# Semaphore accounting for the modulation-row jobs (PE to ScalarE to VectorE) ahead of the pool and recurrent projections

A Trainium2 kernel in raw Bass, reviewed for correctness before it was run.

## The reference

~~~python
import jax, jax.numpy as jnp
from jax import lax
import numpy as np
D_MODEL = 1024
BATCH = 1
SEQ = 256
DEPTH = 1
CTX_LEN = 256
GRID_W = 64
D_RNN = 1024
RNN_HEADS = 4
RNN_HEAD_DIM = D_RNN // RNN_HEADS
CONV_W = 4
LRU_C = 8.0
D_POOL = 1024
POOL_WINDOWS = (2, 4, 8, 16)
POOL_GROUP = D_POOL // len(POOL_WINDOWS)
IN_COLS = 2 * D_RNN + D_POOL + 2 * D_MODEL
N_EXPERTS = 32
TOP_K = 4
D_FF = 1024
SWIGLU_LIMIT = 7.0
SWIGLU_ALPHA = 1.702
EPS = 1e-6
kernel_name = 'hybrid_rglru_pool_moe_block'
def rmsnorm(x, g):
    xf = x.astype(jnp.float32)
    y = xf * lax.rsqrt(jnp.mean(xf * xf, axis=-1, keepdims=True) + EPS)
    return (y * g.astype(jnp.float32)).astype(x.dtype)
def modulate(u, shift, scale):
    return u * (1 + scale) + shift
def dwconv_centred(x, w, b):
    left = CONV_W // 2
    y = lax.conv_general_dilated(x, w[:, None, :], window_strides=(1,),
                                 padding=[(left, CONV_W - 1 - left)],
                                 dimension_numbers=('NWC', 'WIO', 'NWC'),
                                 feature_group_count=x.shape[-1])
    return y + b
def lru_coeffs(xc, wa, ba, wx, bx, lam):
    bsz, t = xc.shape[:2]
    xh = xc.reshape(bsz, t, RNN_HEADS, RNN_HEAD_DIM)
    r = jax.nn.sigmoid(jnp.einsum('bthi,hij->bthj', xh, wa).reshape(bsz, t, D_RNN) + ba)
    i = jax.nn.sigmoid(jnp.einsum('bthi,hij->bthj', xh, wx).reshape(bsz, t, D_RNN) + bx)
    log_a = -LRU_C * r.astype(jnp.float32) * jax.nn.softplus(-lam.astype(jnp.float32))
    a = jnp.exp(log_a)
    mult = jnp.sqrt(-jnp.expm1(2.0 * log_a))
    b = mult * (i * xc).astype(jnp.float32)
    return a, b
def _combine(left, right):
    a_l, b_l = left
    a_r, b_r = right
    return a_l * a_r, a_r * b_l + b_r
def linear_scan(a, b, h0):
    if h0 is not None:
        b = b.at[:, 0].add(a[:, 0] * h0)
    _, h = lax.associative_scan(_combine, (a, b), axis=1)
    return h
def recurrent_states(x_rnn, conv_w, conv_b, wa, ba, wx, bx, lam, h0_f, h0_b):
    xc = dwconv_centred(x_rnn, conv_w, conv_b)
    a_f, b_f = lru_coeffs(xc, wa[0], ba[0], wx[0], bx[0], lam[0])
    a_b, b_b = lru_coeffs(xc, wa[1], ba[1], wx[1], bx[1], lam[1])
    h_f = linear_scan(a_f, b_f, h0_f)
    h_b = jnp.flip(linear_scan(jnp.flip(a_b, 1), jnp.flip(b_b, 1), h0_b), 1)
    return h_f, h_b
def pool_mixer(xp, n_rows, w_grp, scale):
    bsz, t, _ = xp.shape
    line = t // n_rows
    xf = xp.reshape(bsz, n_rows, line, D_POOL).astype(jnp.float32)
    cs = jnp.pad(jnp.cumsum(xf, axis=2), ((0, 0), (0, 0), (1, 0), (0, 0)))
    pos = jnp.arange(line)
    diffs = []
    for gi, w in enumerate(POOL_WINDOWS):
        lo = jnp.clip(pos - w // 2, 0, line)
        hi = jnp.clip(pos + w - w // 2, 0, line)
        seg = cs[..., gi * POOL_GROUP:(gi + 1) * POOL_GROUP]
        mean = (jnp.take(seg, hi, axis=2) - jnp.take(seg, lo, axis=2)) / (hi - lo).astype(jnp.float32)[:, None]
        diffs.append(mean - xf[..., gi * POOL_GROUP:(gi + 1) * POOL_GROUP])
    d = jnp.stack(diffs, axis=-2).astype(xp.dtype)
    y = jnp.einsum('brlgi,gij->brlgj', d, w_grp)
    return y.reshape(bsz, t, D_POOL) * scale
def mixer(u, n_rows, h0_f, h0_b, w_in, conv_w, conv_b, wa, ba, wx, bx, lam,
          pool_w, pool_scale, w_rnn_proj, w_pool_proj, w_out):
    proj = u @ w_in
    x_rnn, g_rnn, x_pool, m_rnn, m_pool = jnp.split(
        proj, [D_RNN, 2 * D_RNN, 2 * D_RNN + D_POOL, 2 * D_RNN + D_POOL + D_MODEL], axis=-1)
    h_f, h_b = recurrent_states(x_rnn, conv_w, conv_b, wa, ba, wx, bx, lam, h0_f, h0_b)
    y_rnn = (h_f + h_b).astype(u.dtype) * jax.nn.gelu(g_rnn)
    y_pool = pool_mixer(x_pool, n_rows, pool_w, pool_scale)
    merged = jax.nn.sigmoid(m_rnn) * (y_rnn @ w_rnn_proj) + jax.nn.sigmoid(m_pool) * (y_pool @ w_pool_proj)
    return merged @ w_out, h_f, h_b
def moe(h, w_r, b_r, w1, b1, w2, b2):
    logits = (h @ w_r + b_r).astype(jnp.float32)
    top_v, top_i = lax.top_k(logits, TOP_K)
    top_w = jax.nn.softmax(top_v, axis=-1)
    comb = jnp.einsum('nk,nke->ne', top_w, jax.nn.one_hot(top_i, N_EXPERTS, dtype=jnp.float32)).astype(h.dtype)
    out = jnp.zeros_like(h)
    for e in range(N_EXPERTS):
        z = h @ w1[e] + b1[e]
        glu = jnp.minimum(z[:, :D_FF], SWIGLU_LIMIT)
        lin = jnp.clip(z[:, D_FF:], -SWIGLU_LIMIT, SWIGLU_LIMIT)
        act = glu * jax.nn.sigmoid(SWIGLU_ALPHA * glu) * (lin + 1)
        out = out + comb[:, e:e + 1] * (act @ w2[e] + b2[e])
    return out
def setup_inputs(seed: int = 0) -> dict:
    key = jax.random.key(seed)
    ks = iter(jax.random.split(key, 40))
    f32 = jnp.float32
    L = DEPTH
    def nrm(shape, scale):
        return jax.random.normal(next(ks), shape, f32) * scale
    def gain(shape):
        return 1.0 + 0.05 * jax.random.normal(next(ks), shape, f32)
    u = jax.random.uniform(next(ks), (L, 2, D_RNN), f32, minval=0.9, maxval=0.999)
    a0 = u ** (1.0 / LRU_C)
    lam = jnp.log(a0) - jnp.log1p(-a0)
    return {
        'x': nrm((BATCH, SEQ, D_MODEL), 1.0),
        'c': nrm((BATCH, D_MODEL), 1.0),
        'ctx': nrm((BATCH, CTX_LEN, D_MODEL), 1.0),
        'c_ctx': nrm((D_MODEL,), 1.0),
        'w_mod': nrm((L, D_MODEL, 6 * D_MODEL), 0.5 * D_MODEL ** -0.5),
        'b_mod': nrm((L, 6 * D_MODEL), 0.02),
        'norm_pre_mix': gain((L, D_MODEL)),
        'norm_post_mix': gain((L, D_MODEL)),
        'norm_pre_ffn': gain((L, D_MODEL)),
        'norm_post_ffn': gain((L, D_MODEL)),
        'w_in': nrm((L, D_MODEL, IN_COLS), D_MODEL ** -0.5),
        'conv_w': nrm((L, CONV_W, D_RNN), CONV_W ** -0.5),
        'conv_b': nrm((L, D_RNN), 0.02),
        'lru_wa': nrm((L, 2, RNN_HEADS, RNN_HEAD_DIM, RNN_HEAD_DIM), RNN_HEAD_DIM ** -0.5),
        'lru_ba': nrm((L, 2, D_RNN), 0.02),
        'lru_wx': nrm((L, 2, RNN_HEADS, RNN_HEAD_DIM, RNN_HEAD_DIM), RNN_HEAD_DIM ** -0.5),
        'lru_bx': nrm((L, 2, D_RNN), 0.02),
        'lru_lambda': lam,
        'pool_w': nrm((L, len(POOL_WINDOWS), POOL_GROUP, POOL_GROUP), POOL_GROUP ** -0.5),
        'pool_scale': 1.0 + 0.1 * jax.random.normal(next(ks), (L, D_POOL), f32),
        'w_rnn_proj': nrm((L, D_RNN, D_MODEL), D_RNN ** -0.5),
        'w_pool_proj': nrm((L, D_POOL, D_MODEL), D_POOL ** -0.5),
        'w_out': nrm((L, D_MODEL, D_MODEL), D_MODEL ** -0.5),
        'router_w': nrm((L, D_MODEL, N_EXPERTS), D_MODEL ** -0.5),
        'router_b': nrm((L, N_EXPERTS), 0.01),
        'exp_w1': nrm((L, N_EXPERTS, D_MODEL, 2 * D_FF), D_MODEL ** -0.5),
        'exp_b1': nrm((L, N_EXPERTS, 2 * D_FF), 0.02),
        'exp_w2': nrm((L, N_EXPERTS, D_FF, D_MODEL), D_FF ** -0.5),
        'exp_b2': nrm((L, N_EXPERTS, D_MODEL), 0.02),
    }
def reference(x, c, ctx, c_ctx, w_mod, b_mod, norm_pre_mix, norm_post_mix, norm_pre_ffn,
              norm_post_ffn, w_in, conv_w, conv_b, lru_wa, lru_ba, lru_wx, lru_bx, lru_lambda,
              pool_w, pool_scale, w_rnn_proj, w_pool_proj, w_out, router_w, router_b,
              exp_w1, exp_b1, exp_w2, exp_b2):
    bsz, seq, d = x.shape
    rows = seq // GRID_W
    for l in range(DEPTH):
        last = l == DEPTH - 1
        mod_lat = (jax.nn.silu(c) @ w_mod[l] + b_mod[l])[:, None, :]
        mod_ctx = jax.nn.silu(c_ctx) @ w_mod[l] + b_mod[l]
        sh1, sc1, g1, sh2, sc2, g2 = jnp.split(mod_lat, 6, axis=-1)
        csh1, csc1, cg1, csh2, csc2, cg2 = jnp.split(mod_ctx, 6, axis=-1)
        mix_w = (w_in[l], conv_w[l], conv_b[l], lru_wa[l], lru_ba[l], lru_wx[l], lru_bx[l],
                 lru_lambda[l], pool_w[l], pool_scale[l], w_rnn_proj[l], w_pool_proj[l], w_out[l])
        u_ctx = modulate(rmsnorm(ctx, norm_pre_mix[l]), csh1, csc1)
        if last:
            hc_f, hc_b = recurrent_states(u_ctx @ w_in[l][:, :D_RNN], conv_w[l], conv_b[l],
                                          lru_wa[l], lru_ba[l], lru_wx[l], lru_bx[l],
                                          lru_lambda[l], None, None)
        else:
            m_ctx, hc_f, hc_b = mixer(u_ctx, 1, None, None, *mix_w)
        u_lat = modulate(rmsnorm(x, norm_pre_mix[l]), sh1, sc1)
        m_lat, _, _ = mixer(u_lat, rows, hc_f[:, -1], hc_b[:, 0], *mix_w)
        x = x + g1 * rmsnorm(m_lat, norm_post_mix[l])
        if not last:
            ctx = ctx + cg1 * rmsnorm(m_ctx, norm_post_mix[l])
        moe_w = (router_w[l], router_b[l], exp_w1[l], exp_b1[l], exp_w2[l], exp_b2[l])
        v_lat = modulate(rmsnorm(x, norm_pre_ffn[l]), sh2, sc2).reshape(-1, d)
        if last:
            f_lat = moe(v_lat, *moe_w).reshape(bsz, seq, d)
        else:
            v_ctx = modulate(rmsnorm(ctx, norm_pre_ffn[l]), csh2, csc2).reshape(-1, d)
            f_all = moe(jnp.concatenate([v_lat, v_ctx], axis=0), *moe_w)
            f_lat = f_all[:bsz * seq].reshape(bsz, seq, d)
            f_ctx = f_all[bsz * seq:].reshape(ctx.shape)
            ctx = ctx + cg2 * rmsnorm(f_ctx, norm_post_ffn[l])
        x = x + g2 * rmsnorm(f_lat, norm_post_ffn[l])
    return x
_drawn_inputs = setup_inputs
def setup_inputs(seed=0):
    import zlib
    import numpy as np
    out = dict(_drawn_inputs(seed))
    spreads = {}
    factors = {'norm_post_ffn': 4.13, 'lru_ba': 8.0, 'lru_bx': 8.0, 'exp_b1': 8.0, 'exp_b2': 8.0}
    for name, (base, spread) in spreads.items():
        noise = np.random.default_rng([zlib.crc32(name.encode()), seed]).standard_normal(out[name].shape)
        drawn = base * np.exp(spread * noise) if base else spread * noise
        out[name] = __import__('jax').numpy.asarray(drawn.astype(out[name].dtype))
    for name, factor in factors.items():
        out[name] = (out[name] * factor).astype(out[name].dtype)
    return out
~~~

## The kernel before

This version deadlocked:

~~~text
DeadlockException: Deadlock detected!
simulate(): machine quiescent with 23 timeline(s) still parked — deadlock:
  core 0 I-1129: parked on SemWait { wait: SyncWait { sync_type: semaphore, id: 127, ant_name: Some("w_used"), wait_mode: sem_ge_imm, wait_value: Some(1), wait_reg: None }, receive_overhead_ns: 35 }
  core 0 I-1131: parked on DeviceAcquire { device: Engine { engine: Pool, component: WAIT_STAGE }, role: OTHER, parts: DeviceParts { mask: 65535, mode: 0 } }
  core 0 I-1133: parked on DeviceAcquire { device: Engine { engine: Pool, component: WAIT_STAGE }, role: OTHER, parts: DeviceParts { mask: 65535, mode: 0 } }
  core 0 I-1135: parked on DeviceAcquire { device: Engine { engine: Pool, component: WAIT_STAGE }, role: OTHER, parts: DeviceParts { mask: 65535, mode: 0 } }
  core 0 I-1137: parked on DeviceAcquire { device: Engine { engine: Pool, component: WAIT_STAGE }, role: OTHER, parts: DeviceParts { mask: 65535, mode: 0 } }
  core 0 I-1139: parked on DeviceAcquire { device: Engine { engine: Pool, component: WAIT_STAGE }, role: OTHER, parts: DeviceParts { mask: 65535, mode: 0 } }
  core 0 I-1141: parked on DeviceAcquire { device: Engine { engine: Pool, component: WAIT_STAGE }, role: OTHER, parts: DeviceParts { mask: 65535, mode: 0 } }
  core 0 I-1143: parked on DeviceAcquire { device: Engine { engine: Pool, component: WAIT_STAGE }, role: OTHER, parts: DeviceParts { mask: 65535, mode: 0 } }
[cut]
~~~

Parts that the change does not touch are left out, as marked.

~~~python
from contextlib import ExitStack
import numpy as np
import concourse.bass as bass
from concourse import mybir
F32 = mybir.dt.float32
I32 = mybir.dt.int32
U32 = mybir.dt.uint32
ALU = mybir.AluOpType
ACT = mybir.ActivationFunctionType
AX = mybir.AxisListType
ds = bass.ds
P = 128
D = 1024
KT = D // P
SEQ = 256
CTX = 256
TOK = CTX + SEQ
TT = SEQ // P
HEADS = 4
ROW = 64
ROWS = SEQ // ROW
PAD = 8
PROW = ROW + 2 * PAD
CONV = 4
E = 32
TOPK = 4
SLOTS = 64
MORE = 16
ITEMS = E + MORE
EPS = 1e-6
LIMIT = 7.0
ALPHA = 1.702
CHUNK = 256
CW = KT * CHUNK
BANK = 512
CPI = 12
HALF = 512
LAST = (E - 1) * CPI
NSLOT = 18
ACC, TMP, WIN, M2, UT, XC, ROWS_AT = 0, 3, 7, 9, 13, 15, 17
RING_SLOTS = [2, 10, 11, 12]
RING = len(RING_SLOTS)
MOD_SLOTS = RING_SLOTS + [ACC, ACC + 1, TMP, TMP + 1]
OUT_SLOTS = [XC, XC + 1, ACC, ACC + 1]
EARLY = [UT, UT + 1, WIN, WIN + 1, TMP, TMP + 1, TMP + 2, TMP + 3]
WSLOTS = NSLOT
RING_CHUNKS = 4 + 2 * HEADS + 4 + 12 + 16 + 1 + 8
GM_AFTER = [0, 0, 1, 1, 2, 2, 2, 2, 2, 2, 1, 1]
# ... lines 49 to 51 left out
COL = {}
# ... lines 53 to 57 left out
NVEC = P + 64
def front_plan():
# ... lines 60 to 70 left out
    plan += [("pw", g, "A") for g in range(4)]
    plan += [("rs", n, "A") for n in range(8)]
    plan += [("pp", c, "V") for c in range(4)]
    plan += [("rp", c, "V") for c in range(4)]
# ... lines 75 to 78 left out
def build(nc, I, out):
    ctx = ExitStack()
    with ctx:
        def sb(name, shape, dt=F32):
            return ctx.enter_context(nc.sbuf_tensor(name, shape, dt))
        def sem(name):
            return ctx.enter_context(nc.semaphore(name))
# ... lines 86 to 92 left out
        RB = sb("RB", [P, 1408])
# ... lines 94 to 96 left out
        psum = [ctx.enter_context(nc.psum_tensor(f"bank{b}", [P, BANK], F32)) for b in range(8)]
# ... lines 98 to 112 left out
        stat = sb("stat", [P, 32])
        b1r = sb("b1r", [P, HALF])
        bsel = sb("bsel", [P, 4 * SLOTS])
        rw = sb("rw", [P, KT * E])
# ... lines 117 to 135 left out
        scratch = slot(M2, D)
        modrow = temps[:, 0:HALF]
        iotaI = nc.alloc_sbuf_tensor_at("iotaI", [P, 512], I32, offset=RB_at)
        acc = [slot(ACC), slot(ACC + 1)]
        row = {"g1": slot(ROWS_AT, D), "sc2": arena[:, ROWS_AT * CW + D:(ROWS_AT + 1) * CW], "sh2": b2buf[:, :], "g2": g2row[:, :]}
        ACC_ROWS = [("g1", "sh2"), ("sc2", "g2")]
        o = WIN * CW
        GP = 2 * ROWS * PROW
        xpp = arena[:, o:o + 4 * GP].rearrange("p (g r q) -> p g r q", g=4, q=PROW)
        winA = arena[:, o + 4 * GP:o + 5 * GP].rearrange("p (r q) -> p r q", q=PROW)
        winB = arena[:, o + 5 * GP:o + 6 * GP].rearrange("p (r q) -> p r q", q=PROW)
        CP = CTX + CONV - 1
        xrp = RB[:, 0:4 * CP].rearrange("p (b s t) -> p b s t", b=2, s=2)
        def tmp(n):
            a = TMP * CW + n * 1024
            return arena[:, a:a + 1024].rearrange("p (j t) -> p j t", j=2)
        thr, thi, tnh, rt, amul, bb, hs = (tmp(n) for n in range(7))
        dec = thr
        brow = {g: arena[:, TMP * CW + n * D:TMP * CW + (n + 1) * D] for n, g in enumerate(("g1", "sh2", "sc2", "g2"))}
        nrow = {g: arena[:, TMP * CW + (n + 4) * D:TMP * CW + (n + 5) * D] for n, g in enumerate(("g1", "sc2", "g2"))}
        last_ring = [RING_SLOTS[(RING_CHUNKS - RING + n) % RING] for n in range(RING)]
        ORDER = EARLY + last_ring + OUT_SLOTS + [M2, ROWS_AT]
        wslot = [slot(n).rearrange("p (k n) -> p k n", k=2) for n in ORDER]
        lg = RB[:, 0:64].rearrange("p (t e) -> p t e", t=TT)
        mx = RB[:, 64:80].rearrange("p (t k) -> p t k", t=TT)
        ixf = RB[:, 80:96].rearrange("p (t k) -> p t k", t=TT)
        ew = RB[:, 96:104].rearrange("p (t k) -> p t k", t=TT)
        mask = RB[:, 128:192].rearrange("p (t e) -> p t e", t=TT)
        oh = RB[:, 192:448].rearrange("p (t k e) -> p t k e", t=TT, k=TOPK)
        ohw = RB[:, 448:704].rearrange("p (t k e) -> p t k e", t=TT, k=TOPK)
        cnt = RB[0:MORE, 704:736]
        ovr = RB[0:MORE, 736:832].rearrange("p (r e) -> p r e", r=3)
        ovs = RB[0:MORE, 832:864]
        inc = RB[0:MORE, 864:896]
        combT = RB[0:E, 896:1152]
        posr = RB[0:MORE, 1152:1248].rearrange("p (r e) -> p r e", r=3)
        exc = RB[0:MORE, 1248:1280]
        look = RB[0:MORE, 192:384].rearrange("p (q n) -> p q n", q=2)
        tabf = RB[0:MORE, 384:386]
        ixu = sb("ixu", [P, 16], U32)
        b2s = b2buf[0:E, :]
        rank_v = rank[:, :].rearrange("p (t e) -> p t e", t=TT)
        comb_v = comb[:, :].rearrange("p (t e) -> p t e", t=TT)
        sel = hot[:, 0:128].rearrange("p (t c) -> p t c", t=TT)
        selw = hot[:, 128:384].rearrange("p (t c) -> p t c", t=TT)
        gt = hot[:, 384:640]
        xg = temps[:, 0:512].rearrange("p (h j c) -> p h j c", h=2, j=4)
        xgt = temps[:, 512:1024]
        actT = temps[:, 1024:1536].rearrange("p (h j c) -> p h j c", h=2, j=4)
        yS = temps[:, 1536:2048]
        glu, sg, lin, actf = (temps[:, 2048 + q * HALF:2560 + q * HALF] for q in range(4))
        mout = temps[:, 0:2048].rearrange("p (t d) -> p t d", t=TT)
        wo_w = [slot(n).rearrange("p (k n) -> p k n", k=2) for n in OUT_SLOTS]
        bselq = bsel[:, :].rearrange("p (q c) -> p q c", q=4)
        ring_landed = [sem(f"ring_landed{r}") for r in range(RING)]
        expert_landed = [sem(f"expert_landed{n}") for n in range(WSLOTS)]
        vecs_landed, tokens_landed, late_landed = sem("vecs_landed"), sem("tokens_landed"), sem("late_landed")
        xres_landed, b2_landed = sem("xres_landed"), sem("b2_landed")
        w_used = sem("w_used")
        mod_landed = [sem(f"mod_landed{n}") for n in range(KT)]
        mod_used, mod_turned, gm_done, uT_act, uT_dve = (
            sem(n) for n in ("mod_used", "mod_turned", "gm_done", "uT_act", "uT_dve"))
        row_read, modrow_ready, coef_read, wo_landed, wo_done = (
            sem(n) for n in ("row_read", "modrow_ready", "coef_read", "wo_landed", "wo_done"))
        brow_landed, rows_ready = sem("brow_landed"), sem("rows_ready")
        bsel_ready, xgt_ready, xT_done, xg_ready = sem("bsel_ready"), sem("xgt_ready"), sem("xT_done"), sem("xg_ready")
        actT_done, actT_ready = sem("actT_done"), sem("actT_ready")
        out_written = sem("out_written")
        consts_ready, pads_ready = sem("consts_ready"), sem("pads_ready")
        job_done = sem("job_done")
        read_act, read_dve = sem("read_act"), sem("read_dve")
        ssq_ready, rstd_var, rstd_root, tok_scaled = sem("ssq_ready"), sem("rstd_var"), sem("rstd_root"), sem("tok_scaled")
        silu_th, silu_ready = sem("silu_th"), sem("silu_ready")
        lam_abs, lam_exp, lru_consts = sem("lam_abs"), sem("lam_exp"), sem("lru_consts")
        mod_ready = sem("mod_ready")
        conv_done = sem("conv_done")
        gates_done, gates_read, coef_ready, lru_done = sem("gates_done"), sem("gates_read"), sem("coef_ready"), sem("lru_done")
        gelu_ready, yrnn_ready, pool_ready = sem("gelu_ready"), sem("yrnn_ready"), sem("pool_ready")
        merged_ready = sem("merged_ready")
        ssq2_ready, var2, root2, x1_ready, v_ready, ssq3_ready, var3, root3 = (
            sem(n) for n in ("ssq2_ready", "var2", "root2", "x1_ready", "v_ready", "ssq3_ready", "var3", "root3"))
        neg_max, exps_ready, mask_ready, comb_ready = (
            sem(n) for n in ("neg_max", "exps_ready", "mask_ready", "comb_ready"))
        table_ready, table_done, items_ready = sem("table_ready"), sem("table_done"), sem("items_ready")
        sel_ready, selw_ready, gather_done = sem("sel_ready"), sem("selw_ready"), sem("gather_done")
        glu_ready, sig_ready, act_ready = sem("glu_ready"), sem("sig_ready"), sem("act_ready")
        spread_done, gt_ready, y_ready, scatter_done = (
            sem(n) for n in ("spread_done", "gt_ready", "y_ready", "scatter_done"))
        ssq4_ready, var4, root4, out_ready = sem("ssq4_ready"), sem("var4"), sem("root4"), sem("out_ready")
        act_warm = sem("act_warm")
        act_chain, dve_chain, pool_chain, tail_chain = sem("act_chain"), sem("dve_chain"), sem("pool_chain"), sem("tail_chain")
        plan = front_plan()
        number, reads = {}, {"A": 0, "V": 0}
        read_at = []
        for kind, n, reader in plan:
            if kind in ("lru", "gm"):
                continue
            number[kind, n] = len(read_at)
            reads[reader] += 1
            read_at.append((reader, reads[reader]))
        JOBS = len(read_at)
        def bank_of(kind, n):
            return psum[4 + number[kind, n] % 4]
        def cols(w, c):
            return w[:, c * CHUNK:(c + 1) * CHUNK].rearrange("(k p) n -> p k n", p=P)
        w_in, w_mod = I["w_in"][0], I["w_mod"][0]
        chunks, chunk_no = [], {}
        for kind, n, _ in plan:
            c = None
            if kind == "gm":
                k, h = n // 2, n % 2
                c = [(w_mod[k * P:(k + 1) * P, (h + 1) * CW:(h + 2) * CW].rearrange("p (a n) -> p a n", a=1), 0)]
            elif kind == "xr" and n % 2 == 0:
                c = [(cols(w_in, n // 2), 0)]
            elif kind == "lru":
                h, d = n // 2, n % 2
                c = [(I[w][0, d, h].rearrange("(k p) n -> p k n", p=P), q * 512)
                     for q, w in enumerate(("lru_wa", "lru_wx"))]
# ... lines 254 to 268 left out
        def chunk_used(n):
# ... lines 270 to 274 left out
            if kind in ("xr", "pw"):
                m += {"xr": 1, "pw": 3}[kind]
            return job_done, number[kind, m] + 1
        NF = len(chunks)
        assert NF == RING_CHUNKS
# ... lines 280 to 304 left out
        def _(sp):
# ... lines 306 to 311 left out
            for n, parts in enumerate(chunks):
# ... lines 313 to 331 left out
                if n == chunk_no["pp", 2]:
                    sp.wait_ge(job_done, number["mp", 3] + 1)
                    load_expert(0, 0, 0)
                    load_expert(0, 0, 1)
                if n == chunk_no["pp", 3]:
                    sp.wait_ge(job_done, number["pw", 3] + 1)
                    load_expert(0, 0, 2)
                    load_expert(0, 0, 3)
                if n == chunk_no["rp", 0]:
                    sp.wait_ge(job_done, number["rs", 7] + 1)
                    for c in range(4):
                        sp.dma_start(wo_w[c], I["w_out"][0, c * 256:(c + 1) * 256, :].rearrange(
                            "(k p) n -> p k n", p=P)).then_inc(wo_landed, 16)
            sp.wait_ge(rows_ready, 1)
            for c in range(4, 8):
# ... lines 347 to 350 left out
            sp.dma_start(x1, I["x"][0].rearrange("(t p) d -> p t d", p=P)).then_inc(xres_landed, 16)
            sp.wait_ge(wo_done, 2 * TT)
            for c in range(4):
                load_expert(1, 1, c)
# ... lines 355 to 418 left out
        def _(pe):
            mm = nc.tensor.matmul
            job = [0]
            def start_job():
                m = job[0]
                if m >= 4:
                    reader, count = read_at[m - 4]
                    pe.wait_ge(read_act if reader == "A" else read_dve, count)
                return psum[4 + m % 4]
            def end_job(ins):
# ... lines 429 to 434 left out
            def wo():
                pe.wait_ge(merged_ready, 4)
                pe.wait_ge(gates_read, 2 * HEADS)
                pe.wait_ge(wo_landed, 16 * 4)
                for t in range(TT):
                    for h in range(2):
                        for k in range(KT):
                            last = mm(psum[2 * t + h][:, :], mgT[:, k, t * P:(t + 1) * P],
                                      wo_w[k // 2][:, k % 2, h * HALF:(h + 1) * HALF], start=(k == 0), stop=(k == KT - 1))
                        last.then_inc(wo_done, 1)
            def mod_columns(k0, k1):
                if k0 == 0:
                    pe.wait_ge(silu_ready, 1)
                for k in range(k0, k1):
                    pe.wait_ge(mod_landed[k], 16)
                    for q in range(4):
                        last = mm(psum[0][32 * q:32 * q + 32, :], sT[:, 32 * k:32 * k + 32],
                                  slot(MOD_SLOTS[k])[:, q * HALF:(q + 1) * HALF], start=(k == 0), stop=(k == KT - 1))
                    last.then_inc(mod_used, 1)
            pe.wait_ge(consts_ready, 1)
            pe.wait_ge(vecs_landed, 16 * 13)
            for kind, n, _ in plan:
# ... lines 457 to 477 left out
                if kind == "xr" and n == 0:
                    mod_columns(4, KT)
                    pe.wait_ge(modrow_ready, 1)
                    for j in range(4):
                        last = nc.tensor.transpose(psum[1][:, j * P:(j + 1) * P], modrow[:, j * P:(j + 1) * P], ident[:, :])
# ... lines 483 to 499 left out
                elif kind in ("xp", "gg", "mr", "mp", "rp", "pp"):
                    if kind == "rp" and n == 0:
                        pe.wait_ge(yrnn_ready, 1)
                    if kind == "pp" and n == 0:
                        pe.wait_ge(read_act, read_at[number["pw", 3]][1])
                    w = arrive(kind, n).rearrange("p (k n) -> p k n", k=KT)
                    src = {"rp": gT, "pp": ypT}.get(kind, uT[:, :, CTX:TOK])
# ... lines 507 to 511 left out
                elif kind == "pw":
# ... lines 513 to 520 left out
                    end_job(last)
                elif kind == "rs":
                    pe.wait_ge(gm_done, 16)
                    end_job(mm(b[:, :], ones[:, :], acc[n // 4][:, n % 4 * HALF:(n % 4 + 1) * HALF], start=True, stop=True))
                elif kind == "vt":
                    t, q = n // 2, n % 2
# ... lines 527 to 533 left out
                elif kind == "lg":
                    if n == 0:
                        pe.wait_ge(late_landed, 16 * 6)
                    pe.wait_ge(read_act, read_at[number["vt", 2 * n]][1])
                    pe.wait_ge(read_dve, read_at[number["vt", 2 * n + 1]][1])
                    for k in range(KT):
                        last = mm(b[:, 0:E], vT[:, k, n * P:(n + 1) * P], rw[:, k * E:(k + 1) * E],
# ... lines 541 to 554 left out
            def bank_read(b):
                reader, count = read_at[max(n for n in range(JOBS) if 4 + n % 4 == b)]
                pe.wait_ge(read_act if reader == "A" else read_dve, count)
            def gather(n):
                pe.wait_ge(sel_ready, n + 1)
                for t in range(TT):
                    for h in range(2):
                        last = mm(psum[6][h * SLOTS:(h + 1) * SLOTS, :], sel[:, t, :], vtok[:, t, h * HALF:(h + 1) * HALF],
                                  start=(t == 0), stop=(t == TT - 1))
                last.then_inc(gather_done, 1)
# ... lines 565 to 569 left out
            def first_map(i):
                for k in range(KT):
                    s = slot_of(i, k)
                    pe.wait_ge(expert_landed[s], landed_at(i, k))
                    for q in range(2):
                        for h in range(2):
                            last = mm(psum[4 + q][h * SLOTS:(h + 1) * SLOTS, :], xg[:, k // 4, k % 4, :],
                                      wslot[s][:, q, h * HALF:(h + 1) * HALF], start=False, stop=(k == KT - 1))
                    last.then_inc(w_used, 1)
            def second_map(i):
                for c in range(8, 12):
                    s = slot_of(i, c)
                    pe.wait_ge(expert_landed[s], landed_at(i, c))
                    for kk in range(2):
                        k = 2 * (c % 4) + kk
                        for h in range(2):
                            last = mm(psum[6][h * SLOTS:(h + 1) * SLOTS, :], actT[:, k // 4, k % 4, :],
                                      wslot[s][:, kk, h * HALF:(h + 1) * HALF], start=(k == 0), stop=(k == KT - 1))
                    last.then_inc(w_used, 1)
            def scatter(n):
# ... lines 590 to 597 left out
            def bias_rows():
                pe.wait_ge(read_dve, read_at[number["ct", 0]][1])
                pe.wait_ge(b2_landed, 16)
                for t in range(TT):
# ... lines 602 to 655 left out
        def _(act):
# ... lines 657 to 663 left out
            def job_of(kind, n):
                act.wait_ge(job_done, number[kind, n] + 1)
                return bank_of(kind, n)
            act.wait_ge(read_dve, 1)
# ... lines 668 to 677 left out
            for q in range(4):
                act.dma_start(b1r[q * E:(q + 1) * E, :], I["exp_b1"][0][:, q * HALF:(q + 1) * HALF]).then_inc(late_landed, 16)
            act.dma_start(rw[:, :].rearrange("p (k e) -> p k e", k=KT),
                          I["router_w"][0].rearrange("(k p) e -> p k e", p=P)).then_inc(late_landed, 16)
            act.dma_start(rb[:, :], I["router_b"].broadcast_to([P, E])).then_inc(late_landed, 16)
            for k in range(1, KT, 2):
                b = job_of("xt", k)
                a.activation(uT[:, k, :], b[:, :], ACT.Copy).then_inc(read_act, 1)
            act.wait_ge(mod_ready, 1)
            for k in range(1, KT, 2):
                act.wait_ge(read_act, read_at[number["xt", k]][1])
                for s in range(2):
                    m = 1 - s
# ... lines 691 to 695 left out
            def take_xr(j):
                b = job_of("xr", j)
                if j >= 2:
                    act.wait_ge(conv_done, j - 1)
                a.activation(xrp[:, j % 2, :, 2:2 + CTX], b[:, :].rearrange("p (s t) -> p s t", s=2),
                             ACT.Copy).then_inc(read_act, 1)
            for j in range(4):
                take_xr(j)
            act.wait_ge(lru_consts, 1)
            for s in range(2 * HEADS):
                h, d = s // 2, s % 2
                act.wait_ge(gates_done, s + 1)
                if s:
                    act.wait_ge(coef_read, s)
                for j in range(2):
                    c = d * KT + 2 * h + j
                    a.activation(thr[:, j, :], psum[j][:, :], ACT.Tanh, bias=lamw[:, 64 + c:65 + c], scale=0.5)
                    ins = a.activation(thi[:, j, :], psum[2 + j][:, :], ACT.Tanh, bias=lamw[:, 80 + c:81 + c], scale=0.5)
                ins.then_inc(gates_read, 1)
                act.wait_ge(gates_read, s + 1)
                for j in range(2):
                    c = d * KT + 2 * h + j
                    a.activation(tnh[:, j, :], thr[:, j, :], ACT.Tanh, bias=lamw[:, 96 + c:97 + c],
                                 scale=lamw[:, 96 + c:97 + c])
                    ins = a.activation(dec[:, j, :], thr[:, j, :], ACT.Exp, bias=lamw[:, 112 + c:113 + c],
                                       scale=lamw[:, 112 + c:113 + c])
                link(ins)
                a.activation(rt, tnh, ACT.Sqrt).then_inc(coef_ready, 1)
                if s < 4:
                    take_xr(s + 4)
                else:
                    gi = s - 4
                    b = job_of("xp", gi)
                    if gi == 0:
                        act.wait_ge(pads_ready, 1)
                    ins = a.activation(xpp[:, gi, :, PAD:PAD + ROW], b[:, :].rearrange("p (r q) -> p r q", q=ROW), ACT.Copy)
                    ins.then_inc(read_act, 1)
            for c in range(4):
                b = job_of("gg", c)
                a.activation(x1b[:, c * 512:(c + 1) * 512], b[:, :], ACT.Copy).then_inc(read_act, 1)
            act.wait_ge(read_act, read_at[number["gg", 3]][1])
            a.activation(x1b[:, :], x1b[:, :], ACT.Gelu_apprx_tanh).then_inc(gelu_ready, 1)
            for kind, dst in (("mr", m1), ("mp", m2)):
                for c in range(4):
                    b = job_of(kind, c)
                    a.activation(dst[:, c * 512:(c + 1) * 512], b[:, :], ACT.Tanh, scale=0.5).then_inc(read_act, 1)
            for gi in range(4):
                b = job_of("pw", gi)
                for j in range(2):
                    c = COL["pool_scale"] + 2 * gi + j
                    ins = a.activation(ypT[:, 2 * gi + j, :], b[:, j * SEQ:(j + 1) * SEQ], ACT.Copy,
                                       scale=vecT[:, c:c + 1])
                ins.then_inc(read_act, 1)
            for n in range(8):
                b = job_of("rs", n)
                r = row[ACC_ROWS[n // 4][n % 4 // 2]]
                a.activation(r[:, n % 2 * HALF:(n % 2 + 1) * HALF], b[:, :], ACT.Copy).then_inc(row_read, 1)
            a.activation(stat[:, 16:18], ones[:, 0:2], ACT.Sqrt).then_inc(act_warm, 1)
            act.wait_ge(act_warm, 1)
            act.wait_ge(merged_ready, 4)
            for t in range(TT):
                for h in range(2):
                    act.wait_ge(wo_done, 2 * t + h + 1)
                    a.activation(scratch[:, h * HALF:(h + 1) * HALF], psum[2 * t + h][:, :], ACT.Square, scale=0.5,
                                 accum_out=small[:, 64 + 2 * t + h:65 + 2 * t + h]).then_inc(ssq2_ready, 1)
                    act.wait_ge(ssq2_ready, 2 * t + h + 1)
                act.wait_ge(var2, t + 1)
                a.activation(stat[:, 16 + t:17 + t], stat[:, 14 + t:15 + t], ACT.Sqrt).then_inc(root2, 1)
                act.wait_ge(x1_ready, t + 1)
                a.activation(scratch[:, :], x1[:, t, :], ACT.Square,
                             accum_out=stat[:, 20 + t:21 + t]).then_inc(ssq3_ready, 1)
                act.wait_ge(ssq3_ready, t + 1)
                act.wait_ge(var3, t + 1)
                a.activation(stat[:, 24 + t:25 + t], stat[:, 22 + t:23 + t], ACT.Sqrt).then_inc(root3, 1)
            for t in range(TT):
                b = job_of("vt", 2 * t)
                a.activation(vT[:, 0:4, t * P:(t + 1) * P], b[:, :].rearrange("p (j t) -> p j t", j=4),
                             ACT.Copy).then_inc(read_act, 1)
            for t in range(TT):
                act.wait_ge(neg_max, t + 1)
                a.activation(ew[:, t, :], mx[:, t, 0:TOPK], ACT.Exp, bias=stat[:, 28 + t:29 + t],
                             accum_out=stat[:, 30 + t:31 + t]).then_inc(exps_ready, 1)
            def take_tokens(n):
                act.wait_ge(gather_done, n + 1)
                a.activation(xgt, psum[6][:, :], ACT.Copy).then_inc(xgt_ready, 1)
                act.wait_ge(xT_done, n + 1)
                a.activation(xg, psum[4][:, :].rearrange("p (j h c) -> p h j c", j=4, h=2), ACT.Copy).then_inc(xg_ready, 1)
            def item(i, last=False):
                act.wait_ge(glu_ready, i + 1)
                a.activation(sg, glu, ACT.Sigmoid, scale=ALPHA).then_inc(sig_ready, 1)
                if not last:
                    take_tokens(i + 1)
                act.wait_ge(spread_done, i + 1)
                a.activation(gt, psum[5][:, 0:SEQ], ACT.Copy).then_inc(gt_ready, 1)
                act.wait_ge(w_used, i * CPI + CPI)
                a.activation(yS, psum[6][:, :], ACT.Copy).then_inc(y_ready, 1)
            take_tokens(0)
            for i in range(E - 1):
                item(i)
            act.wait_ge(items_ready, 1)
            last_item = act.value_load(more[0:1, 0:1], min_val=0, max_val=MORE - 1) + (E - 1)
            with act.Fori(E - 1, last_item) as i:
                item(i)
            item(last_item, last=True)
            a.activation(small[:, 40:42], ones[:, 0:2], ACT.Sqrt).then_inc(act_warm, 1)
            for t in range(TT):
                act.wait_ge(scatter_done, last_item * 2 + (t + 1))
                for half in range(2):
                    n = 2 * half + t
                    a.activation(glu, psum[2 * t + half][:, :], ACT.Square,
                                 accum_out=small[:, 32 + n:33 + n]).then_inc(ssq4_ready, 1)
# ... lines 807 to 811 left out
        def _(dve):
# ... lines 813 to 818 left out
            def job_of(kind, n):
                dve.wait_ge(job_done, number[kind, n] + 1)
                return bank_of(kind, n)
            def col(name, n=0, w=1):
# ... lines 823 to 827 left out
            L = lambda n: lamw[:, 16 * n:16 * n + 16]
# ... lines 829 to 846 left out
            dve.wait_ge(mod_used, KT)
            v.tensor_copy(modrow, psum[0][:, :]).then_inc(modrow_ready, 1)
            dve.wait_ge(mod_turned, 1)
            bm = col("b_mod", 0, 16).rearrange("p (q j s) -> p q j s", q=4, s=1).broadcast_to([P, 4, 4, 2])
# ... lines 851 to 880 left out
            def conv(j):
                dve.wait_ge(read_act, read_at[number["xr", j]][1])
                o = xc[:, j, :].rearrange("p (s t) -> p s t", s=2)
                x = xrp[:, j % 2]
# ... lines 885 to 893 left out
            for s in range(2 * HEADS):
# ... lines 895 to 900 left out
                v.tensor_scalar(amul, amul, -1.0, 1.0, ALU.mult, ALU.add)
                v.scalar_tensor_tensor(bb, bb, 0.5, rt, ALU.mult, ALU.mult).then_inc(coef_read, 1)
                dve.wait_ge(coef_read, s + 1)
                for j in range(2):
                    ca, cb = amul[:, j, 0:CTX], bb[:, j, 0:CTX]
# ... lines 906 to 911 left out
                    if d:
                        ca, cb = ca[:, ::-1], cb[:, ::-1]
                    o = hs[:, j, CTX:TOK] if d else hT[:, 2 * h + j, :]
                    ins = v.tensor_tensor_scan(o, ca, cb, hs[:, j, CTX - 1:CTX], ALU.mult, ALU.add)
                if d:
                    link(ins)
                    for j in range(2):
                        q = 2 * h + j
                        ins = v.tensor_tensor(hT[:, q, :], hT[:, q, :], hs[:, j, CTX:TOK][:, ::-1], ALU.add)
                ins.then_inc(lru_done, 1)
                dve.wait_ge(lru_done, s + 1)
                if s < 4:
                    conv(s + 4)
            pos = slotno[:, 0:ROW]
            for gi, w in enumerate((2, 4, 8, 16)):
                q = icnt[:, gi * ROW:(gi + 1) * ROW]
                t = winA[:, 0, 0:ROW]
                link(v.tensor_scalar(t, pos, -1.0, float(ROW), ALU.mult, ALU.add))
                link(v.tensor_scalar(t, t, w / 2.0, None, ALU.min))
                link(v.tensor_scalar(q, pos, w / 2.0, None, ALU.min))
                link(v.tensor_tensor(q, q, t, ALU.add))
            link(v.reciprocal(icnt[:, :], icnt[:, :]))
            for gi in range(4):
                dve.wait_ge(read_act, read_at[number["xp", gi]][1])
                x = xpp[:, gi]
                p, q = winA, winB
                link(v.tensor_tensor(p[:, :, 1:80], x[:, :, 0:79], x[:, :, 1:80], ALU.add))
                if gi >= 1:
                    link(v.tensor_tensor(q[:, :, 2:79], p[:, :, 1:78], p[:, :, 3:80], ALU.add))
                    p, q = q, p
                if gi >= 2:
                    link(v.tensor_tensor(q[:, :, 4:77], p[:, :, 2:75], p[:, :, 6:79], ALU.add))
                    p, q = q, p
                if gi >= 3:
                    link(v.tensor_tensor(q[:, :, 8:72], p[:, :, 4:68], p[:, :, 12:76], ALU.add))
                    p, q = q, p
                inv = icnt[:, gi * ROW:(gi + 1) * ROW].rearrange("p (a q) -> p a q", a=1).broadcast_to(
                    [P, 2 * ROWS, ROW])
                xs = x[:, :, PAD:PAD + ROW]
                link(v.tensor_tensor(p[:, :, 8:72], p[:, :, 8:72], inv, ALU.mult))
                v.tensor_tensor(xs, p[:, :, 8:72], xs, ALU.subtract).then_inc(pool_ready, 1)
                dve.wait_ge(pool_ready, gi + 1)
            for n in range(16):
                k, h = n // 2, n % 2
                c = chunk_no["gm", n]
                dve.wait_ge(ring_landed[c % RING], landed[c])
                w, s_k = chunk_of("gm", n), sT[:, 32 * k:32 * k + 1]
                if k == 0:
                    v.tensor_scalar(acc[h], w, s_k, None, ALU.mult).then_inc(gm_done, 1)
                else:
                    dve.wait_ge(gm_done, n - 1)
                    v.scalar_tensor_tensor(acc[h], w, s_k, acc[h], ALU.mult, ALU.add).then_inc(gm_done, 1)
            dve.wait_ge(gelu_ready, 1)
            v.tensor_tensor(x1b[:, :], vtokb[:, :], x1b[:, :], ALU.mult).then_inc(yrnn_ready, 1)
            dve.wait_ge(row_read, 8)
            dve.wait_ge(brow_landed, 16 * 7)
            for g in ("g1", "sh2", "sc2", "g2"):
                ins = v.tensor_tensor(row[g], row[g], brow[g], ALU.add)
            link(ins)
            v.scalar_tensor_tensor(row["g1"], row["g1"], 0.5, nrow["g1"], ALU.mult, ALU.mult)
            v.scalar_tensor_tensor(row["sc2"], row["sc2"], 1.0, nrow["sc2"], ALU.add, ALU.mult)
            v.tensor_tensor(row["g2"], row["g2"], nrow["g2"], ALU.mult).then_inc(rows_ready, 1)
            dve.wait_ge(rows_ready, 1)
            for c in range(4):
                r = slice(c * 512, (c + 1) * 512)
                if c == 0:
                    dve.wait_ge(read_act, read_at[number["mp", 3]][1])
                b = job_of("pp", c)
                v.scalar_tensor_tensor(m2[:, r], m2[:, r], 1.0, b[:, :], ALU.add, ALU.mult).then_inc(read_dve, 1)
            for c in range(4):
                r = slice(c * 512, (c + 1) * 512)
                b = job_of("rp", c)
                v.scalar_tensor_tensor(m1[:, r], m1[:, r], 1.0, b[:, :], ALU.add, ALU.mult).then_inc(read_dve, 1)
                dve.wait_ge(read_dve, read_at[number["rp", c]][1])
                v.tensor_tensor(m1[:, r], m1[:, r], m2[:, r], ALU.add).then_inc(merged_ready, 1)
            for t in range(TT):
                for h in range(2):
                    dve.wait_ge(wo_done, 2 * t + h + 1)
                    r = slice(h * HALF, (h + 1) * HALF)
                    ins = v.tensor_tensor(mG[:, t, r], psum[2 * t + h][:, :], row["g1"][:, r], ALU.mult)
                dve.wait_ge(ssq2_ready, 2 * t + 2)
                link(v.tensor_tensor(stat[:, 12 + t:13 + t], small[:, 64 + 2 * t:65 + 2 * t], small[:, 65 + 2 * t:66 + 2 * t], ALU.add))
                v.tensor_scalar(stat[:, 14 + t:15 + t], stat[:, 12 + t:13 + t], 1.0 / D, EPS, ALU.mult, ALU.add).then_inc(var2, 1)
                dve.wait_ge(root2, t + 1)
                link(v.reciprocal(stat[:, 18 + t:19 + t], stat[:, 16 + t:17 + t]))
                dve.wait_ge(xres_landed, 16)
                v.scalar_tensor_tensor(x1[:, t, :], mG[:, t, :], stat[:, 18 + t:19 + t], x1[:, t, :],
                                       ALU.mult, ALU.add).then_inc(x1_ready, 1)
                dve.wait_ge(x1_ready, t + 1)
                link(v.tensor_tensor(vtok[:, t, :], x1[:, t, :], row["sc2"], ALU.mult))
                dve.wait_ge(ssq3_ready, t + 1)
                v.tensor_scalar(stat[:, 22 + t:23 + t], stat[:, 20 + t:21 + t], 1.0 / D, EPS, ALU.mult, ALU.add).then_inc(var3, 1)
                dve.wait_ge(root3, t + 1)
                link(v.reciprocal(stat[:, 26 + t:27 + t], stat[:, 24 + t:25 + t]))
                v.scalar_tensor_tensor(vtok[:, t, :], vtok[:, t, :], stat[:, 26 + t:27 + t], row["sh2"],
                                       ALU.mult, ALU.add).then_inc(v_ready, 1)
            ib = ecol[:, 0:E].rearrange("p (k e) -> p k e", k=1).broadcast_to([P, TOPK, E])
            for t in range(TT):
                b = job_of("vt", 2 * t + 1)
                v.tensor_copy(vT[:, 4:8, t * P:(t + 1) * P], b[:, :].rearrange("p (j t) -> p j t", j=4)).then_inc(read_dve, 1)
                b = job_of("lg", t)
                v.tensor_tensor(lg[:, t, :], b[:, 0:E], rb[:, :], ALU.add).then_inc(read_dve, 1)
                dve.wait_ge(read_dve, read_at[number["lg", t]][1])
                link(v.max(mx[:, t, :], lg[:, t, :]))
                v.tensor_scalar(stat[:, 28 + t:29 + t], mx[:, t, 0:1], -1.0, None, ALU.mult).then_inc(neg_max, 1)
                link(v.max_index(ixu[:, 8 * t:8 * t + 8], mx[:, t, :], lg[:, t, :]))
                link(v.tensor_copy(ixf[:, t, :], ixu[:, 8 * t:8 * t + 8]))
                xb = ixf[:, t, 0:TOPK].rearrange("p (k e) -> p k e", e=1).broadcast_to([P, TOPK, E])
                link(v.tensor_tensor(oh[:, t], ib, xb, ALU.is_equal))
# ... lines 1021 to 1048 left out
            weighted(0, 0)
            dve.wait_ge(read_dve, read_at[number["rk", 0]][1])
            for r in range(3):
                ins = v.tensor_scalar(ovr[:, r, :], cnt, float(SLOTS * (r + 1)), None, ALU.is_gt)
# ... lines 1053 to 1074 left out
            STEPS = 2
# ... lines 1076 to 1111 left out
            for t in range(TT):
                for half in range(2):
                    r = slice(half * HALF, (half + 1) * HALF)
                    dve.wait_ge(ssq4_ready, 2 * t + half + 1)
                    ins = v.tensor_tensor(mout[:, t, r], psum[2 * t + half][:, :], row["g2"][:, r], ALU.mult)
# ... lines 1117 to 1124 left out
_INS = ["x", "c", "ctx", "c_ctx", "w_mod", "b_mod", "norm_pre_mix", "norm_post_mix", "norm_pre_ffn",
# ... lines 1126 to 1128 left out
def kernel(**inputs):
# ... lines 1130 to 1133 left out
    for name in _INS:
        a = np.ascontiguousarray(inputs[name])
        arrays[f"in_{name}"] = a
        aps[name] = nc.dram_tensor(f"in_{name}", a.shape, mybir.dt.from_np(a.dtype), kind="ExternalInput").ap()
    out = nc.dram_tensor("out", (1, SEQ, D), F32, kind="ExternalOutput").ap()
# ... lines 1139 to 1142 left out
~~~

## The change

The four latent modulation rows g1, sh2, sc2 and g2 are accumulated on VectorE from streamed `w_mod` chunks. Eight `rs` jobs on TensorE then sum them across partitions, and ScalarE copies them out of PSUM. The change makes ScalarE report these eight copies on `read_act`, the semaphore on which the job plan counts every ScalarE bank read. VectorE waits for the planned count of `rs` 7, and the separate `row_read` semaphore is removed.

~~~diff
--- before.py
+++ after.py
@@ -194,10 +194,10 @@
         w_used = sem("w_used")
         mod_landed = [sem(f"mod_landed{n}") for n in range(KT)]
         mod_used, mod_turned, gm_done, uT_act, uT_dve = (
             sem(n) for n in ("mod_used", "mod_turned", "gm_done", "uT_act", "uT_dve"))
-        row_read, modrow_ready, coef_read, wo_landed, wo_done = (
-            sem(n) for n in ("row_read", "modrow_ready", "coef_read", "wo_landed", "wo_done"))
+        modrow_ready, coef_read, wo_landed, wo_done = (
+            sem(n) for n in ("modrow_ready", "coef_read", "wo_landed", "wo_done"))
         brow_landed, rows_ready = sem("brow_landed"), sem("rows_ready")
         bsel_ready, xgt_ready, xT_done, xg_ready = sem("bsel_ready"), sem("xgt_ready"), sem("xT_done"), sem("xg_ready")
         actT_done, actT_ready = sem("actT_done"), sem("actT_ready")
         out_written = sem("out_written")
@@ -748,9 +748,9 @@
                 ins.then_inc(read_act, 1)
             for n in range(8):
                 b = job_of("rs", n)
                 r = row[ACC_ROWS[n // 4][n % 4 // 2]]
-                a.activation(r[:, n % 2 * HALF:(n % 2 + 1) * HALF], b[:, :], ACT.Copy).then_inc(row_read, 1)
+                a.activation(r[:, n % 2 * HALF:(n % 2 + 1) * HALF], b[:, :], ACT.Copy).then_inc(read_act, 1)
             a.activation(stat[:, 16:18], ones[:, 0:2], ACT.Sqrt).then_inc(act_warm, 1)
             act.wait_ge(act_warm, 1)
             act.wait_ge(merged_ready, 4)
             for t in range(TT):
@@ -962,9 +962,9 @@
                     dve.wait_ge(gm_done, n - 1)
                     v.scalar_tensor_tensor(acc[h], w, s_k, acc[h], ALU.mult, ALU.add).then_inc(gm_done, 1)
             dve.wait_ge(gelu_ready, 1)
             v.tensor_tensor(x1b[:, :], vtokb[:, :], x1b[:, :], ALU.mult).then_inc(yrnn_ready, 1)
-            dve.wait_ge(row_read, 8)
+            dve.wait_ge(read_act, read_at[number["rs", 7]][1])
             dve.wait_ge(brow_landed, 16 * 7)
             for g in ("g1", "sh2", "sc2", "g2"):
                 ins = v.tensor_tensor(row[g], row[g], brow[g], ALU.add)
             link(ins)
~~~

## The check

The check is the build for the chip, then a run in the instruction-level simulator with its race detector on. The run must end, and the outputs must be finite and agree with the reference within bounds. The ways it can end:

A. it passes
B. a data race: two accesses to the same memory (SBUF, PSUM or DRAM) that nothing orders, a PSUM bank conflict among them
C. a semaphore race: a wait that different increments can meet, or an increment or clear that is not ordered with a wait and can change what the wait sees
D. deadlock or hang: instructions wait on each other for ever, whether the build finds the cycle, the simulator stops, or the run times out
E. NaN or inf turns up in an output or on the way
F. wrong values: finite, but they differ from the reference by more than the check allows
G. a read of memory that was never written or still holds another tile's data, or an access out of bounds
H. the build refuses the kernel: no space, an operand or instruction that the hardware rules do not allow, or a check of the builder such as low-precision accumulation
I. the chip stops the program with an error

## The review, before the run

**The earlier stall.** The plan lists `("rs", n, "A")`, so `read_at` gives each rs job its own `read_act` count. ScalarE incremented `row_read` instead. In `start_job`, rs 4 waits for the read of job m-4, which is rs 0, and that count never came. Pool's wait on `w_used` >= 1 was downstream of this.

**Counts now.** ScalarE handles pw 0–3, then rs 0–7, then vt 0 and vt 2, with one increment per job. The visible plan has the same order.
- rs 0–3 wait for the reads of pw 0–3, and rs 4–7 for rs 0–3.
- pp 0–3 wait for rs 4–7, and rp 0–3 for the VectorE reads of pp 0–3.
- Only ScalarE instructions raise `read_act` in the code shown, so no other increment can meet the new VectorE wait.

**Cycles.**
- VectorE raises `gm_done` to 16 and `yrnn_ready` before it waits for rs 7. PE needs only `gm_done`, the pw reads and the reads of rs 0–3 to finish the rs jobs.
- SP stops after chunk rp 0 for `job_done` of rs 7, which does not depend on pp or rp.
- The rp chunks reuse ring slots after earlier jobs. SP waits for `rows_ready` only after the ring loop. No cycle is visible.
- The `brow` loads are hidden. VectorE needs all 7 before it can read pp.

**Buffers.**
- `acc`: PE reads it after `pe.wait_ge(gm_done, 16)`. The w_out load into ACC and XC follows rs 7. Through `gm_done` that also follows VectorE's last use of `xc`.
- Rows: VectorE's in-place add follows the read of rs 7, so all eight copies have landed. `link(ins)` covers the four adds on an in-order engine.
- TMP: `brow` and `nrow` take 7 x 1024 of the 8192 words in four slots. Expert chunks 4–7 replace them only after `rows_ready`, which is on the last reader.
- M2: `scratch` overlays `m2`. ScalarE waits for `merged_ready` 4, after the last read of `m2`.
- Ring: 4+8+4+12+16+1+8 = 53 chunks, and `last_ring` starts at 49 % 4 = 1, matching rp 0. ORDER has 8+4+4+2 = 18 slots, equal to NSLOT.
- PSUM 0–3: `wo` waits for `gates_read` 8, so the gate banks are free.

**Least trusted place.** In the w_out phase ScalarE squares `psum[2 * t + h]` after `wo_done` 2t+h+1. VectorE multiplies the same bank by `row["g1"]` after the same count. The `ssq2_ready` wait comes only after both halves, so nothing orders the two reads. The Trainium skill's page "PSUM — Partial Sum Buffer" says that two engines on one bank and quadrant collide even when both only read. The final norm does order its readers, through `ssq4_ready`. There is no read/write hazard on the data, so the outcome turns on whether the detector counts unordered reads of one bank. The earlier run stopped before this phase, so it gives no evidence either way.

**Numerics.** Columns from (h+1)*2048 give (g1, sh2) and (sc2, g2), matching `ACC_ROWS`. Column 32k of `sT` is the latent vector, consistent with `m = 1 - s`. An all-ones stationary operand sums over partitions and broadcasts the result. The 0.5 in g1, and in the Square scale, undoes the doubled sigmoid from `1 + tanh`. sc2 gets +1 and then its gain.

**Not visible.** The placement of `mG`, the waits before the x residual load, and the loads into M2, ROWS_AT and `b2buf` cannot be checked. Everything from rs 4 on did not run in the previous version. A remaining use of `row_read` in hidden lines would stop the build, but nothing shown suggests one.

The new accounting closes the known cycle, and the visible later phases balance. The unordered pair of bank reads is the main reservation.

A 57%, B 19%, C 3%, D 8%, E 1%, F 7%, G 2%, H 2%, I 1%

Forecast: A.

## The result

The version failed with a data race.

~~~text
PsumBankConflict: PSUM bank conflict (core 0): Activation READ(bank0) and the earlier DVE READ(bank0) both use PSUM bank 0, partitions 0-31, and nothing orders them: the earlier instruction is DVE instruction #234 and engine Activation is only synchronized with DVE instructions through #233. Two engines may not access one 2048-byte PSUM bank within the same 32-partition quadrant at the same time, reads included and whether or not their bytes overlap (here partitions 0-127 on DVE and 0-127 on Activation): the bank is one single-ported RAM per partition and the hardware does not arbitrate. On trn2 the NEFF runs to completion and NRT reports TRAINIUM_NC_ERROR_TYPE_PSUM_COLLISION (NRT_EXEC_COMPLETED_WITH_ERR, code 1004), a colliding read can return corrupted data and a colliding Activation or DVE write is mostly dropped; measured for every pairing of a PE write, an Activation read or write and a DVE read or write in one block, clean across quadrants and across banks. Order the two with a semaphore wait, or put them on different banks. (neuron-cc's scheduler fences such pairs, in a pass concourse does not run; Tile serializes the accesses to each PSUM bank.)
Prior Instruction I-6256 : DVE TensorTensor wait:S[wo_done]>=1 out=[dt.float32@temps_set+2048:[[4096, 128], [1, 512]]] in=[dt.float32@bank0_set:[[512, 128], [1, 512]], dt.float32@arena_set+34816:[[36864, 128], [1, 512]]] op=AluOpType.mult 
Current Instruction I-5401 : ACT Activation wait:S[wo_done]>=1 out=[dt.float32@arena_set+18432:[[36864, 128], [1, 512]], dt.float32@small_set+64:[[160, 128], [1, 1]]] in=[dt.float32@bank0_set:[[512, 128], [1, 512]], 0, 0.5, 0] func=ActivationFunctionType.Square  update:S[ssq2_ready]++1
~~~

## The repair

A later version passed the same check. Against the failing version:

~~~diff
--- before.py
+++ after.py
@@ -980,22 +980,21 @@
                 v.scalar_tensor_tensor(m2[:, r], m2[:, r], 1.0, b[:, :], ALU.add, ALU.mult).then_inc(read_dve, 1)
             for c in range(4):
                 r = slice(c * 512, (c + 1) * 512)
                 b = job_of("rp", c)
                 v.scalar_tensor_tensor(m1[:, r], m1[:, r], 1.0, b[:, :], ALU.add, ALU.mult).then_inc(read_dve, 1)
                 dve.wait_ge(read_dve, read_at[number["rp", c]][1])
                 v.tensor_tensor(m1[:, r], m1[:, r], m2[:, r], ALU.add).then_inc(merged_ready, 1)
             for t in range(TT):
                 for h in range(2):
-                    dve.wait_ge(wo_done, 2 * t + h + 1)
+                    dve.wait_ge(ssq2_ready, 2 * t + h + 1)
                     r = slice(h * HALF, (h + 1) * HALF)
                     ins = v.tensor_tensor(mG[:, t, r], psum[2 * t + h][:, :], row["g1"][:, r], ALU.mult)
-                dve.wait_ge(ssq2_ready, 2 * t + 2)
                 link(v.tensor_tensor(stat[:, 12 + t:13 + t], small[:, 64 + 2 * t:65 + 2 * t], small[:, 65 + 2 * t:66 + 2 * t], ALU.add))
                 v.tensor_scalar(stat[:, 14 + t:15 + t], stat[:, 12 + t:13 + t], 1.0 / D, EPS, ALU.mult, ALU.add).then_inc(var2, 1)
                 dve.wait_ge(root2, t + 1)
                 link(v.reciprocal(stat[:, 18 + t:19 + t], stat[:, 16 + t:17 + t]))
                 dve.wait_ge(xres_landed, 16)
                 v.scalar_tensor_tensor(x1[:, t, :], mG[:, t, :], stat[:, 18 + t:19 + t], x1[:, t, :],
                                        ALU.mult, ALU.add).then_inc(x1_ready, 1)
                 dve.wait_ge(x1_ready, t + 1)
                 link(v.tensor_tensor(vtok[:, t, :], x1[:, t, :], row["sc2"], ALU.mult))
~~~

## Why

**The fault.** ScalarE and VectorE read the same PSUM bank of the w_out result, and both are released by the same semaphore value. In ScalarE's block, for each `t` and `h`:

`act.wait_ge(wo_done, 2 * t + h + 1)`, then an `ACT.Square` of `psum[2 * t + h][:, :]` that ends in `.then_inc(ssq2_ready, 1)`.

In VectorE's block, for the same `t` and `h`:

`dve.wait_ge(wo_done, 2 * t + h + 1)`, then `v.tensor_tensor(mG[:, t, r], psum[2 * t + h][:, :], row["g1"][:, r], ALU.mult)`.

`wo_done` orders TensorE's write before each reader. It does not order the readers against each other. VectorE's first wait on these Squares, `dve.wait_ge(ssq2_ready, 2 * t + 2)`, stands after both VectorE reads of that `t`. It protects the sums in `small`, not the banks.

**The message, counted out.** Both instructions carry `wait:S[wo_done]>=1` and read `bank0_set`, so 2t+h+1 = 1 and t = h = 0.
- ScalarE's outputs are `arena_set+18432`, which is M2 * CW = 9 * 2048 (`scratch`), and `small_set+64`, which is column 64 + 2t + h at zero.
- VectorE's second input is `arena_set+34816`, which is ROWS_AT * CW = 17 * 2048, the first half of row g1.

The VectorE read is #234, and ScalarE is synchronized with VectorE only through #233. ScalarE's last visible wait on VectorE is `act.wait_ge(merged_ready, 4)`. The code raises that count in the last `m1` add, directly before this multiply. That fits #233, although the numbering itself is not shown. The same pair of waits stands on banks 1 to 3. The run stopped at the first.

**What the change did.** The lines at fault are identical before and after it. Moving the rs copies from `row_read` to `read_act` did its own job. In job order rs 0 comes before rs 4, and `start_job` for rs 4 waits for the read count of rs 0, which previously never arrived on `read_act`. The failing run reached `wo_done` >= 1, which lies behind `merged_ready` 4 and so behind the rs, pp and rp jobs. The old stall had kept the kernel from reaching the conflict.

**The repair.** The effective line is `dve.wait_ge(ssq2_ready, 2 * t + h + 1)` in place of the `wo_done` wait. `ssq2_ready` rises once per Square, on completion, so its value 2t+h+1 says that ScalarE has finished with bank 2t+h. Since that Square itself waited for `wo_done` 2t+h+1, TensorE's write is still ordered before VectorE's read. The two reads now run one after the other, which cures the conflict and does more than silence the check.

No cycle arises. Inside the `h` loop the Squares of one `t` wait for `wo_done` and for earlier Squares, and ScalarE waits for `var2` t+1 after both. For t = 1, ScalarE first needs `var2` 1, `x1_ready` 1 and `var3` 1, and VectorE raises all three before its own t = 1 reads.

The removed `dve.wait_ge(ssq2_ready, 2 * t + 2)` has no part in the cure. At h = 1 the new wait has the same value, so the old line became redundant.

**Not settled.** No run shows what values the unordered version would have produced. The simulator stopped at the conflict, so the phases after it were not run in the failing version. The later version passed the whole check.

## On a chip

Yes, if the two reads overlap in time, which their common release by `wo_done` makes likely. The Trainium skill's page "PSUM — Partial Sum Buffer" reports that a ScalarE read against a VectorE read of one bank and quadrant raises `PSUM_COLLISION` (status 1004) and that colliding readers mostly get wrong data, which here would be `mG` and the sums of squares behind the norm. That rests on the page's measurements with back-to-back streams; this kernel was not run on a chip.

## The review in hindsight

The review found the exact pair and the missing order ("nothing orders the two reads"), yet chose A.

The reservation stopped at "There is no read/write hazard on the data, so the outcome turns on whether the detector counts unordered reads of one bank." That sentence is true, but the doubt was left open although the material to close it was at hand. Choice B of the check names a PSUM bank conflict among the races. The skill page cited in the same paragraph counts reads against reads, so the absence of a data hazard was no defence.

The kernel's own final norm pointed the same way, and the review noted it. There VectorE waits for `ssq4_ready` at `2 * t + half + 1` before it reads the bank that ScalarE squares. The same pattern in the w_out phase lacked that wait.

With the unordered pair proved from visible lines, 19% for B was far too low. The sentence "The earlier run stopped before this phase, so it gives no evidence either way" was right. It meant that no earlier run spoke for a pass in this phase.

The accounting of `read_act` and the verdict that the known cycle was closed were right. The run went past that point into the w_out phase.

## What to carry to other kernels

When a change clears a deadlock, review the code behind the old stall as new code, because the stalled run did not test it. For every PSUM bank and quadrant with two reading engines, look for semaphore waits, direct or through another engine, that put one reader's completion before the other's read. A shared wait on the producer orders neither reader against the other, and on trn2 reads of one bank and quadrant by two engines at the same time conflict just as a read and a write do.
